# A change to a kernel

A Trainium2 kernel in raw Bass. Each change is traced through the code before it is run; then its result is given, and at the end why.

## The inputs

From the reference program:

~~~python
D_MODEL = 1024
BATCH = 1
SEQ = 256
DEPTH = 2
DEC_BATCH = 8
DEC_SEQ = 1
PAST_LEN = 2048
PAGE_SIZE = 128
D_MIX = D_MODEL
D_CONV = D_MIX // 2
D_LRU = D_MIX - D_CONV
N_LRU_HEADS = 8
LRU_HEAD_DIM = D_LRU // N_LRU_HEADS
SHORT_CONV_W = 3
LRU_CONV_W = 4
LRU_C = 8.0
D_IN = 3 * D_CONV + 2 * D_LRU
N_MEM = 256
N_MEM_HEADS = 4
MEM_HEAD_DIM = D_MODEL // N_MEM_HEADS
D_FF = 2816
N_EXPERTS = 8
TOP_K = 2
D_FF_EXPERT = 1408
N_DENSE = (DEPTH + 1) // 2
N_MOE = DEPTH // 2
EPS = 1e-6
kernel_name = 'hybrid_shortconv_rglru_xattn_moe_step'
~~~

The reference program's inputs, by name, type and shape:

~~~text
x_prompt: float32 [1, 256, 1024]
x_sample: float32 [8, 1, 1024]
state_shortconv: float32 [2, 8, 2, 512]
state_lru_conv: float32 [2, 8, 3, 512]
state_lru_h: float32 [2, 8, 512]
cache_mem_k: float32 [2, 8, 256, 4, 256]
cache_mem_v: float32 [2, 8, 256, 4, 256]
mem_prompt: float32 [1, 256, 1024]
norm_mix: float32 [2, 1024]
w_in: float32 [2, 1024, 2560]
w_short_conv: float32 [2, 3, 512]
w_lru_conv: float32 [2, 4, 512]
b_lru_conv: float32 [2, 512]
w_lru_a: float32 [2, 8, 64, 64]
b_lru_a: float32 [2, 512]
w_lru_x: float32 [2, 8, 64, 64]
b_lru_x: float32 [2, 512]
lru_lambda: float32 [2, 512]
norm_conv_out: float32 [2, 512]
norm_lru_out: float32 [2, 512]
w_mix_out: float32 [2, 1024, 1024]
norm_xattn: float32 [2, 1024]
norm_mem: float32 [2, 1024]
w_q: float32 [2, 1024, 1024]
w_k: float32 [2, 1024, 1024]
w_v: float32 [2, 1024, 1024]
w_o: float32 [2, 1024, 1024]
norm_ffn: float32 [2, 1024]
w_ff_gate: float32 [1, 1024, 2816]
w_ff_up: float32 [1, 1024, 2816]
w_ff_down: float32 [1, 2816, 1024]
w_router: float32 [1, 1024, 8]
w_moe_gate: float32 [1, 8, 1024, 1408]
w_moe_up: float32 [1, 8, 1024, 1408]
w_moe_down: float32 [1, 8, 1408, 1024]
norm_final: float32 [1024]
~~~

## The kernel

This version passes the check below. Parts that the changes do not touch are left out, as marked.

~~~python
import concourse.bass as bass
from concourse import mybir
from contextlib import ExitStack
import numpy as np
D = 1024
KT = D // 128
SEQ, DEC = 256, 8
T = SEQ + DEC
DEPTH = 2
G = 4
NZ = 20
MEM = 256
MT = MEM // 128
# ... lines 14 to 19 left out
RAWS = 4
# ... lines 21 to 28 left out
K_A, IN, V, K_B, MIX, K_C, Q, O = 0, 2, 12, 16, 17, 21, 22, 26
# ... lines 30 to 43 left out
ZL, ZC, ZX, ZG, ZB = 0, 4, 8, 12, 16
# ... lines 45 to 54 left out
def build(nc, x_in, mem_in, pk_in, dense_in, gu_in, down_in, moe_in, lru_in, router_in, cache_in,
# ... lines 56 to 60 left out
    with ctx:
# ... lines 62 to 76 left out
        sml = sb("sml", [128, G, NOC])
        nsp = sb("nsp", [128, DEPTH, 2, G])
        spt = sb("spt", [128, 4, DEPTH, G])
# ... lines 80 to 91 left out
        lru_w = at("lru_w", 32768, [128, 2, G, 128])
# ... lines 93 to 97 left out
        vt = at("vt", 32768, [128, MT, D])
        z = at("z", 40960, [128, NZ, T])
        sq = at("sq", 40960, [128, KT, T])
        xc, rg, ig, av = (at(nm, 62080 + 4224 * i, [128, G, T]) for i, nm in enumerate(("xc", "rg", "ig", "av")))
        th = at("th", 40960, [128, G, T])
        hs = at("hs", 45184, [128, G, T])
# ... lines 104 to 148 left out
        ps = ctx.enter_context(nc.psum_tensor("ps", [128, 8, 512], f32))
        raw_full = [sem(f"raw_full{i}") for i in range(RAWS)]
        spare_full = [sem(f"spare_full{i}") for i in range(2)]
        hi_done, lo_done, pe_done, evac = sem("hi_done"), sem("lo_done"), sem("pe_done"), sem("evac")
# ... lines 153 to 158 left out
        xc_done, gates_mm, gates_act, gate_a, u_w, u_sq = (sem(n) for n in (
            "xc_done", "gates_mm", "gates_act", "lru_a_done", "lru_w_done", "lru_root"))
# ... lines 161 to 168 left out
        n_fold, pool_c, iu_done, sc_done = (sem(n) for n in (
# ... lines 170 to 175 left out
        g_in, g_exp, sp_in, sp_exp, ya_done, gs_cp = (sem(n) for n in (
# ... lines 177 to 203 left out
        def sq_of(name, k):
            n = 0
            for q in NORMS:
                if q == name:
                    return n + k
                n += 1 if q[:2] in ("co", "lo") else 4
        @block.sync
        def _(sp):
# ... lines 212 to 230 left out
            for l in range(DEPTH):
                L = LAYER0[l]
                used = CACHES * l
                first = 0 if l else RAWS
                for j in range(1, first):
                    load(dense_in[l, j], 0, L + j, DW)
                looped(lambda j: dense_in[l, j + first], L + first, O - first, DW)
# ... lines 238 to 240 left out
                sp.wait_ge(pe_done, 2 * (L + K_C) + 2)
# ... lines 242 to 248 left out
                    sp.dma_start(spare[:, c], cache_in[l, 8 + c]).then_inc(spare_full[c], 16)
                for c, held in ((6, 2), (7, 3), (10, 4), (11, 5), (12, 6), (13, 7), (14, 10), (15, 11)):
                    sp.wait_ge(cache_used, used + held + 1)
                    cache(l, c)
                for i in range(4):
                    sp.wait_ge(cache_used, used + 13 + i)
                    k = (L + O + i) % RAWS
                    sp.dma_start(raw[:, k, 0:DW], dense_in[l, O + i]).then_inc(raw_full[k], 16)
                if l == 0:
                    looped(lambda j: gu_in[j], GU0, 22, DW)
                    looped(lambda j: down_in[j], DOWN0, 8, CW)
            for u in range(RAWS):
                load(moe_in[u], 0, MOE0 + u, CW)
            sp.wait_ge(route, 1)
            rounds = sp.value_load(cnt_i[0:1, 0:1], min_val=1, max_val=3)
            with sp.Fori(0, rounds) as r:
                with sp.Fori(0, 3) as p:
                    for u in range(RAWS, RAWS + PAIR_CHUNKS):
                        load(moe_in[p * PAIR_CHUNKS + u], r * 96 + p * 24, MOE0 + u, CW)
                for u in range(72 + RAWS, 96 + RAWS):
                    load(moe_in[u % 96], r * 96, MOE0 + u, CW)
            for j in range(2):
                sp.wait_ge(n_h, nh_of("fin", 4 * j + 4))
                sp.dma_start(y_out[:, 4 * j:4 * j + 4], hf[:, 4 * j:4 * j + 4]).then_inc(s_y, 16)
            sp.wait_ge(s_y, 32)
        @block.gpsimd
        def _(pool):
            fold_chain = Chain(pool, pool_c)
            def fold(name, buf):
                for j in range(3):
                    pool.wait_ge(n_sq, sq_of(name, j + 1))
                    fold_chain(pool.tensor_tensor(buf[:, 2 * j], buf[:, 2 * j], buf[:, 2 * j + 1], ALU.add))
                    fold_chain.wait()
                    if j:
                        ins = pool.tensor_tensor(buf[:, 0], buf[:, 0], buf[:, 2 * j], ALU.add)
                        if j == 1:
                            fold_chain(ins)
                        else:
                            ins.then_inc(n_fold, 1)
            def fold_group(name, buf):
                pool.wait_ge(n_sq, sq_of(name, 1))
                fold_chain(pool.tensor_tensor(buf[:, 0:2], buf[:, 0:2], buf[:, 2:4], ALU.add))
                fold_chain.wait()
                pool.tensor_tensor(buf[:, 0], buf[:, 0], buf[:, 1], ALU.add).then_inc(n_fold, 1)
            pool.memset(ones[:], 1.0).then_inc(consts, 1)
            pool.memset(ident[:], 0.0).then_inc(consts, 1)
            pool.memset(epsb[:], EPS).then_inc(consts, 1)
            pool.wait_ge(consts, 3)
            pool.affine_select(out=ident[:], in_=ident[:], compare_op=ALU.not_equal, fill=1.0, base=0,
                               pattern=[[-1, 128]], channel_multiplier=1).then_inc(consts, 1)
            for l in range(DEPTH):
                L = LAYER0[l]
                if l:
                    pool.wait_ge(pe_done, 2 * L)
                pool.memset(lru_w[:], 0.0).then_inc(lruw_zero, 1)
                pool.wait_ge(lruw_zero, l + 1)
                for m in range(2):
                    for half in range(2):
                        q = slice(64 * half, 64 * half + 64)
                        pool.dma_start(lru_w[q, m, :, q], lru_in[l, m, half]).then_inc(s_lruw, 16)
                pool.wait_ge(evac, L + IN + 6)
# ... lines 310 to 318 stand in the diff
                pool.dma_start(v_out[l], vt[:]).then_inc(s_kv, 16)
                pool.wait_ge(sm_done, l + 1)
                pool.dma_start(small_out[l], sml[:]).then_inc(s_small, 16)
                fold(f"xattn{l}", sq)
                pool.wait_ge(evac, L + K_C + 1)
                pool.dma_start(k_out[l], kt[:]).then_inc(s_kv, 16)
                pool.wait_ge(n_lo, pair_of(f"xattn{l}", 4))
                pool.memset(qm[:], 0.0).then_inc(zeros, 1)
                pool.memset(ptm[:], 0.0).then_inc(zeros, 1)
                if l == DEPTH - 1:
                    pool.wait_ge(s_small, 16 * DEPTH)
                    pool.wait_ge(s_kv, 32 * DEPTH)
                    pool.wait_ge(at_lo, 6 * DEPTH)
                    pool.dma_start(rw[:], router_in).then_inc(s_rw, 16)
                    pool.memset(wr_hi[:].bitcast(f32), 0.0).then_inc(consts, 1)
                    pool.memset(wr_lo[:].bitcast(f32), 0.0).then_inc(consts, 1)
                    pool.iota(iot_i[:], pattern=[[1, 128]], base=0, channel_multiplier=0).then_inc(consts, 1)
                    pool.memset(one_b[:], 1.0).then_inc(consts, 1)
                    pool.memset(valid[:], 1.0).then_inc(consts, 1)
                    pool.memset(ht_hi[:, 2].bitcast(f32), 0.0).then_inc(consts, 1)
                    pool.memset(ht_lo[:, 2].bitcast(f32), 0.0).then_inc(consts, 1)
                    pool.wait_ge(consts, 11)
                    pool.affine_select(out=valid[:, 2], in_=valid[:, 2], compare_op=ALU.is_gt, fill=0.0, base=DEC,
                                       pattern=[[0, E]], channel_multiplier=-1).then_inc(consts, 1)
                    pool.affine_select(out=tri[:], in_=one_b[:], compare_op=ALU.is_gt, fill=0.0, base=0,
                                       pattern=[[1, 128]], channel_multiplier=-1).then_inc(consts, 1)
                fold(f"ffn{l}", sq)
                if l == 0:
                    fold("mix1", sq_d)
        @block.scalar
        def _(act):
            def hi(off, k, s):
                c, w = halves(k)[s]
                m = 2 * k + s
                if s == 0:
                    act.wait_ge(raw_full[k % RAWS], off * (16 // RAWS) + 16 * fills(k))
                if m >= 4:
                    act.wait_ge(pe_done, off * 2 + (m - 3))
                act.activation(whi[m % 4][:, 0:w], raw[:, k % RAWS, c:c + w], ACT.Copy).then_inc(hi_done, 1)
            def step(off, k, body=None, first=False):
                if not first:
                    hi(off, k + 2, 0)
                if body:
                    body()
                if first:
                    hi(off, k + 2, 0)
                hi(off, k + 2, 1)
            def load_table(function):
                act.activation(warm[:], epsb[:], function)
            def square(dst, src):
                act.activation(dst, src, ACT.Square).then_inc(n_sq, 1)
            def root(name, scale):
                w = MEM if name == "mem" else T
                act.wait_ge(n_ss, order[name] + 1)
                act.activation(rt[:, 0:w], ps[:, 4, 0:w], ACT.Sqrt, bias=epsb[:, 0:1], scale=scale).then_inc(n_rt, 1)
            def norm_hi(name, src, dst, ks=range(0, KT, 2)):
                for k in ks:
                    act.wait_ge(n_h, nh_of(name, k + 2))
                    act.activation(dst[:, k:k + 2], src(k), ACT.Copy).then_inc(n_hi, 1)
            def of(buf):
                return lambda k: buf[:, k:k + 2]
            def x_square(k, j, buf):
                def body():
                    act.wait_ge(evac, k + 1)
                    square(buf[:, 2 * j:2 * j + 2], x[:, 2 * j:2 * j + 2])
                return body
            def attn_hi(l, h):
                act.wait_ge(ov_mm, HEADS * l + h + 1)
                act.activation(a_hi[:, HT * h:HT * h + 2, 0:SEQ], ps[:, 2 + h % 2, :].rearrange(
                    "p (a t) -> p a t", a=2), ACT.Copy).then_inc(at_hi, 1)
            act.wait_ge(consts, 4)
            load_table(ACT.Sqrt)
            for j in range(4):
                act.wait_ge(s_mem[j // 2], 16)
                square(sq[:, 2 * j:2 * j + 2, 0:MEM], memn[:, 2 * j:2 * j + 2])
            hi(0, 0, 0)
            hi(0, 0, 1)
            root("mem", 1.0 / D)
            norm_hi("m0", lambda k: hf[:, k:k + 2, 0:MEM], m_hi)
            act.wait_ge(s_x, 16)
            for j in range(4):
                square(sq_x[:, 2 * j:2 * j + 2], x[:, 2 * j:2 * j + 2])
            hi(0, 1, 0)
            hi(0, 1, 1)
            for l in range(DEPTH):
                L = LAYER0[l]
                P = pk[:, l, :]
                step(0, L + K_A, lambda: root(f"mix{l}", 1.0 / D))
                norm_hi(f"mix{l}", of(hf), a_hi)
                step(0, L + K_A + 1)
                def sigmoids(t0):
                    def body():
                        for t in (t0, t0 + 1):
                            act.wait_ge(gates_mm, G * l + t + 1)
                            act.activation(rg[:, t], ps[:, 4 + 2 * (t % 2), 0:T], ACT.Sigmoid,
                                           bias=P[:, PK["b_a"] + t:PK["b_a"] + t + 1]).then_inc(gates_act, 1)
                            act.activation(ig[:, t], ps[:, 5 + 2 * (t % 2), 0:T], ACT.Sigmoid,
                                           bias=P[:, PK["b_x"] + t:PK["b_x"] + t + 1]).then_inc(gates_act, 1)
                    return body
                def decay():
                    act.wait_ge(gates_act, 2 * G * (l + 1))
                    act.wait_ge(sp_ready, 2)
                    for t in range(G):
                        act.activation(av[:, t], rg[:, t], ACT.Exp, scale=nsp[:, l, 0, t:t + 1])
                        act.activation(th[:, t], rg[:, t], ACT.Tanh, scale=nsp[:, l, 1, t:t + 1]).then_inc(gate_a, 1)
                def lru_root():
                    act.wait_ge(u_w, 2 * l + 1)
                    act.activation(th[:], th[:], ACT.Sqrt).then_inc(u_sq, 1)
                def gelu():
                    act.wait_ge(evac, L + IN + 8)
                    act.activation(z[:, ZG:ZG + G], z[:, ZG:ZG + G], ACT.Gelu_apprx_tanh).then_inc(gelu_done, 1)
                    load_table(ACT.Sqrt)
# ... lines 431 to 441 stand in the diff
                    act.wait_ge(u_w, 2 * l + 2)
                    square(ig[:], hs[:])
# ... lines 444 to 453 stand in the diff
                    step(0, L + MIX + j, x_square(L + MIX + j, j, sq))
                root(f"xattn{l}", 1.0 / D)
                load_table(ACT.Exp)
                norm_hi(f"xattn{l}", of(hf), a_hi)
                step(0, L + K_C)
                step(0, L + Q)
                step(0, L + Q + 1)
                def exps(h):
                    act.wait_ge(sc_max, HEADS * l + h + 1)
                    for t in range(2):
                        act.activation(pr[h % 2][:, t], ps[:, 4 + h % 2, t * MEM:(t + 1) * MEM], ACT.Exp,
                                       bias=stat[:, 2 * h + t:2 * h + t + 1],
                                       accum_out=stat[:, 16 + 2 * h + t:17 + 2 * h + t]).then_inc(sc_exp, 1)
                exps(0)
                exps(1)
                attn_hi(l, 0)
                exps(2)
                attn_hi(l, 1)
                exps(3)
                act.wait_ge(ss_max, l + 1)
                act.activation(ps_s[:], ps[:, 0, 0:MEM], ACT.Exp, bias=stat[:, 32:33],
                               accum_out=stat[:, 34:35]).then_inc(ss_exp, 1)
                attn_hi(l, 2)
                hi(0, L + O, 0)
                hi(0, L + O, 1)
                attn_hi(l, 3)
                act.wait_ge(sot_mm, 2 * l + 2)
                for g in range(2):
                    act.activation(a_hi[:, :, SEQ + 4 * g:SEQ + 4 * g + 4], sample_out(g), ACT.Copy).then_inc(at_hi, 1)
                load_table(ACT.Sqrt)
                hi(0, L + O + 1, 0)
                hi(0, L + O + 1, 1)
                for j in range(4):
                    if j < 3 or l == 0:
                        step(0, L + O + j, x_square(L + O + j, j, sq))
                    else:
                        x_square(L + O + 3, 3, sq)()
                root(f"ffn{l}", 1.0 / D)
                norm_hi(f"ffn{l}", of(hf), a_hi)
                if l:
                    step(0, L + O + 3)
                if l == 0:
                    norm_hi("m1", lambda k: hf[:, k:k + 2, 0:MEM], m_hi)
                    act.wait_ge(n_lo, pair_of("m1", 4))
                    def silu(off, k):
                        def body():
                            act.wait_ge(pe_done, off * 2 + (2 * k + 2))
                            act.wait_ge(evac, off + (k - 1))
                            act.activation(sg[k % 2][:], ps[:, 2 * (k % 2), 0:T], ACT.Silu).then_inc(silu_done, 1)
                        return body
                    with act.Fori(0, 5) as i:
                        for u in range(RAWS):
                            step(i * RAWS, GU0 + u, silu(i * RAWS, GU0 + u))
                    for k in range(GU0 + 20, GU0 + 22):
                        step(0, k, silu(0, k))
                    for j in range(8):
                        step(0, DOWN0 + j, x_square(DOWN0 + j, j // 2, sq_d) if j % 2 else None)
            for i in range(6):
                t, half = i // 2, i % 2
                w = TT[t][1]
                for part, dst in enumerate((ht_hi, ht_lo)):
                    act.wait_ge(tk_mm, 2 * i + part + 1)
                    act.activation(dst[0:w, t, half * 512:half * 512 + 512], ps[0:w, 4 + 2 * (i % 2) + part, :],
                                   ACT.Copy).then_inc(tk_cp, 1)
            def gather_hi(n, gs=range(4)):
                for g in gs:
                    act.wait_ge(ga_mm, n * 8 + (2 * g + 1))
                    act.activation(xg_hi[:, 2 * g:2 * g + 2, :], ps[:, 4 + 2 * (g % 2), :].rearrange(
                        "p (a c) -> p a c", a=2), ACT.Copy).then_inc(ga_hi, 1)
# ... lines 523 to 528 left out
            with act.Fori(0, rounds) as r:
                with act.Fori(0, 4) as p:
                    it = r * 4 + p
                    off = r * 96 + p * 24
                    def hidden_hi(e):
                        for b in range(3):
                            w = 512 if b < 2 else 384
                            act.wait_ge(hx_mm, it * 6 + (3 * e + b + 1))
                            act.activation(hx_hi[e][:, 4 * b:4 * b + w // 128].rearrange("p a c -> p (a c)"),
                                           ps[:, 4 + b, 0:w], ACT.Copy).then_inc(hx_h, 1)
                    for e in range(2):
                        for q in range(4):
                            k = MOE0 + 8 * e + 2 * q
                            def silu_q():
                                act.wait_ge(pe_done, off * 2 + (2 * k + 2))
                                act.wait_ge(evac, off + (k - 2))
# ... lines 545 to 547 left out
                            step(off, k, silu_q)
                            step(off, k + 1)
                    for e in range(2):
                        for q in range(4):
                            k = MOE0 + 16 + 4 * e + q
                            def scaled_hi():
                                act.wait_ge(pe_done, off * 2 + (2 * k + 2))
                                if e == 0 and q == 0:
                                    act.wait_ge(gs_cp, it + 1)
                                act.activation(y_part(a_hi, e, q), ps[:, k % 4, 0:DQ], ACT.Copy,
# ... lines 558 to 562 left out
                            step(off, k, scaled_hi)
# ... lines 564 to 569 left out
        def _(dve):
# ... lines 571 to 574 left out
            def lo(off, k, s):
                c, w = halves(k)[s]
                m = 2 * k + s
                dve.wait_ge(hi_done, off * 2 + (m + 1))
                dve.tensor_tensor(wlo[m % 4][:, 0:w], raw[:, k % RAWS, c:c + w], whi[m % 4][:, 0:w].bitcast(f32),
                                  ALU.subtract).then_inc(lo_done, 1)
            def banks(k, w):
                b = 2 * (k % 2)
                return ps[:, b:b + 2, 0:w]
            def step(off, k, read, extra=None, first=None, split=True, late=False):
                if first:
                    first()
                if split and not late:
                    lo(off, k + 2, 0)
                dve.wait_ge(pe_done, off * 2 + (2 * k + 2))
                read().then_inc(evac, 1)
                if extra:
                    dve.wait_ge(evac, off + (k + 1))
                    extra()
                if late:
                    lo(off, k + 2, 0)
                if split:
                    lo(off, k + 2, 1)
# ... lines 598 to 606 left out
            def norm(name, gain, l):
# ... lines 608 to 610 left out
                for k in range(KT):
                    dve.scalar_tensor_tensor(out=hf[:, k], in0=x[:, k], scalar=col(l, gain, k), in1=rstd[:],
                                             op0=ALU.mult, op1=ALU.mult).then_inc(n_h, 1)
# ... lines 614 to 618 left out
            def mem_operand(l):
                if l:
                    dve.wait_ge(n_lo, pair_of("m1", 0))
                for k in range(KT):
                    dve.scalar_tensor_tensor(out=hf[:, k, 0:MEM], in0=memn[:, k], scalar=col(l, "g_mem", k),
                                             in1=rstm[:], op0=ALU.mult, op1=ALU.mult).then_inc(n_h, 1)
# ... lines 625 to 629 left out
            lam = pk[:, :, PK["lam"]:PK["lam"] + G]
            dve.scalar_tensor_tensor(out=spt[:, 0], in0=lam, scalar=-1.0, in1=lam, op0=ALU.mult,
                                     op1=ALU.max).then_inc(sp_in, 1)
            lo(0, 0, 0)
            lo(0, 0, 1)
# ... lines 635 to 638 left out
            lo(0, 1, 0)
            lo(0, 1, 1)
            def softplus():
                dve.wait_ge(sp_exp, 1)
                chain(dve.tensor_scalar(spt[:, 2], spt[:, 1], 2.0, None, ALU.add))
                chain.wait()
                chain(dve.reciprocal(spt[:, 3], spt[:, 2]))
                chain.wait()
                chain(dve.tensor_tensor(spt[:, 0], spt[:, 1], spt[:, 3], ALU.mult))
                chain.wait()
                chain(dve.tensor_tensor(spt[:, 1], spt[:, 0], spt[:, 0], ALU.mult))
                chain.wait()
                chain(dve.tensor_scalar(spt[:, 2], spt[:, 1], 1.0 / 19, None, ALU.mult))
                for c in range(17, 1, -2):
                    chain.wait()
                    chain(dve.scalar_tensor_tensor(out=spt[:, 2], in0=spt[:, 2], scalar=1.0 / c, in1=spt[:, 1],
                                                   op0=ALU.add, op1=ALU.mult))
                chain.wait()
                chain(dve.scalar_tensor_tensor(out=spt[:, 2], in0=spt[:, 2], scalar=1.0, in1=spt[:, 0],
                                               op0=ALU.add, op1=ALU.mult))
                chain(dve.tensor_scalar(spt[:, 3], lam, -1.0, 0.0, ALU.mult, ALU.max))
                chain.wait()
                chain(dve.scalar_tensor_tensor(out=spt[:, 2], in0=spt[:, 2], scalar=2.0, in1=spt[:, 3],
                                               op0=ALU.mult, op1=ALU.add))
                chain.wait()
                for i, c in enumerate((-8.0, 8.0)):
                    dve.tensor_scalar(nsp[:, :, i, :], spt[:, 2], c, None, ALU.mult).then_inc(sp_ready, 1)
            for l in range(DEPTH):
                L = LAYER0[l]
                st_lc = pk[:, l, PK["st_lc"]:PK["st_lc"] + 96].rearrange("p (t k) -> p t k", t=G)
                st_sc = pk[:, l, PK["st_sc"]:PK["st_sc"] + 64].rearrange("p (t k) -> p t k", t=G)
                st_h = pk[:, l, PK["st_h"]:PK["st_h"] + 32].rearrange("p (t k) -> p t k", t=G)
                def keys(j, k, **kw):
                    step(0, k, lambda: dve.tensor_copy(kt[:, 2 * j:2 * j + 2], banks(k, MEM)), **kw)
                keys(0, L + K_A)
                norm(f"mix{l}", "g_mix", l)
                keys(1, L + K_A + 1)
                def small(name, w, src, shift=0):
                    c = OC[name] + shift
                    return dve.tensor_copy(sml[:, :, c:c + w], src)
                def conv_tap(dst, src, name, state, taps, tap):
                    chain.wait()
                    s = taps - 1 - tap
                    for t in range(G):
                        w = col(l, name, 4 * tap + t)
                        chain(dve.scalar_tensor_tensor(out=dst[:, t, s:SEQ], in0=src[:, t, 0:SEQ - s], scalar=w,
                                                       in1=dst[:, t, s:SEQ], op0=ALU.mult, op1=ALU.add))
                        c = 8 * tap
                        chain(dve.scalar_tensor_tensor(out=dst[:, t, SEQ:T], in0=state[:, t, c:c + 8], scalar=w,
                                                       in1=dst[:, t, SEQ:T], op0=ALU.mult, op1=ALU.add))
                xl, cx, sc = z[:, ZL:ZL + G], z[:, ZC:ZC + G], z[:, ZX:ZX + G]
                def lru_conv_base():
                    for t in range(G):
                        chain(dve.tensor_scalar(xc[:, t], xl[:, t], col(l, "w_lc", 12 + t), col(l, "b_lc", t),
                                                ALU.mult, ALU.add))
                    conv_tap(xc, xl, "w_lc", st_lc, 4, 2)
                def lru_conv_end():
                    conv_tap(xc, xl, "w_lc", st_lc, 4, 0)
                    chain.wait()
                    if l:
                        dve.wait_ge(s_small, 16)
                    small("p_lc", 3, z[:, ZL:ZL + G, SEQ - 3:SEQ]).then_inc(xc_done, 1)
                def lru_states():
                    chain(small("s_lc", 16, st_lc[:, :, 8:24]))
# ... lines 703 to 708 stand in the diff
                    dve.scalar_tensor_tensor(out=th[:], in0=rg[:], scalar=1.0, in1=th[:], op0=ALU.add,
                                             op1=ALU.mult).then_inc(u_w, 1)
                def short_conv():
                    dve.wait_ge(cx_done, l + 1)
                    for t in range(G):
                        chain(dve.tensor_scalar(sc[:, t], cx[:, t], col(l, "w_sc", 8 + t), None, ALU.mult))
                    conv_tap(sc, cx, "w_sc", st_sc, 3, 1)
                def short_conv_end():
                    conv_tap(sc, cx, "w_sc", st_sc, 3, 0)
                    chain.wait()
                    chain(small("p_sc", 2, z[:, ZC:ZC + G, SEQ - 2:SEQ]))
                    small("s_sc", 8, z[:, ZC:ZC + G, SEQ:T], 8).then_inc(sc_done, 1)
                def recurrence():
                    dve.wait_ge(u_sq, l + 1)
                    dve.wait_ge(iu_done, l + 1)
                    dve.wait_ge(sc_done, l + 1)
                    chain(dve.tensor_tensor(ig[:], ig[:], th[:], ALU.mult))
                    chain(dve.tensor_tensor(hs[:, :, SEQ:T], av[:, :, SEQ:T], st_h, ALU.mult))
                    chain.wait()
                    for t in range(G):
                        chain(dve.tensor_tensor_scan(hs[:, t, 0:SEQ], av[:, t, 0:SEQ], ig[:, t, 0:SEQ], 0.0,
                                                     ALU.mult, ALU.add))
                    chain(dve.tensor_tensor(hs[:, :, SEQ:T], hs[:, :, SEQ:T], ig[:, :, SEQ:T], ALU.add))
                    chain.wait()
                    chain(small("p_h", 1, hs[:, :, SEQ - 1:SEQ]))
                    small("s_h", 8, hs[:, :, SEQ:T]).then_inc(sm_done, 1)
                    dve.wait_ge(gelu_done, l + 1)
                    dve.wait_ge(sm_done, l + 1)
                    chain.wait()
                    dve.tensor_tensor(hs[:], hs[:], z[:, ZG:ZG + G], ALU.mult).then_inc(u_w, 1)
                def group_norm(name, src, gain):
                    root_reciprocal(name)
                    for k in range(G):
                        dve.scalar_tensor_tensor(out=src[:, k], in0=src[:, k], scalar=col(l, gain, k), in1=rstd[:],
                                                 op0=ALU.mult, op1=ALU.mult).then_inc(n_h, 1)
# ... lines 744 to 755 stand in the diff
                    group_norm(f"lo{l}", hs, "g_lo")
# ... lines 757 to 768 stand in the diff
                for j in range(4):
                    step(0, L + MIX + j, lambda: add_x(L + MIX + j, j))
                keys(3, L + K_C, first=lambda: norm(f"xattn{l}", "g_x", l))
                for j in range(4):
                    step(0, L + Q + j, lambda: dve.tensor_scalar(qt[:, 2 * j:2 * j + 2], banks(L + Q + j, T),
                                                                  1.0 / 16, None, ALU.mult), split=j < 2)
                dve.wait_ge(evac, L + O)
                dve.wait_ge(zeros, 2 * l + 1)
                for h in range(HEADS):
                    ins = dve.tensor_copy(
                        qm[:].rearrange("p j b c -> p j (b c)")[:, HT * h:HT * h + HT, 8 * h:8 * h + 232:33],
                        qt[:, HT * h:HT * h + HT, SEQ:T])
                    if h < HEADS - 1:
                        chain(ins)
                ins.then_inc(qm_ready, 1)
                def score_max(h):
                    dve.wait_ge(sc_mm, HEADS * l + h + 1)
                    chain(dve.tensor_reduce(stat[:, 8 + 2 * (h % 2):10 + 2 * (h % 2)],
                                            ps[:, 4 + h % 2, :].rearrange("p (t m) -> p t m", t=2), AX.X, ALU.max))
                    chain.wait()
                    dve.tensor_scalar(stat[:, 2 * h:2 * h + 2], stat[:, 8 + 2 * (h % 2):10 + 2 * (h % 2)], -1.0, None,
                                      ALU.mult).then_inc(sc_max, 1)
                def normalised(h):
                    dve.wait_ge(sc_exp, 2 * (HEADS * l + h) + 2)
                    chain(dve.reciprocal(stat[:, 24 + 2 * h:26 + 2 * h], stat[:, 16 + 2 * h:18 + 2 * h]))
                    chain.wait()
                    for t in range(2):
                        ins = dve.tensor_scalar(pr[h % 2][:, t], pr[h % 2][:, t], stat[:, 24 + 2 * h + t:25 + 2 * h + t],
                                                None, ALU.mult)
                    ins.then_inc(sc_nrm, 1)
                def turned(h):
                    dve.wait_ge(pt_mm, HEADS * l + h + 1)
                    dve.tensor_copy(ptr[h % 2][:], ps[:, 6 + h % 2, :].rearrange("p (m t) -> p m t", m=2))\
                       .then_inc(pt_cp, 1)
                def attn_lo(h):
                    dve.wait_ge(at_hi, 6 * l + h + 1)
                    dve.tensor_tensor(a_lo[:, HT * h:HT * h + 2, 0:SEQ],
                                      ps[:, 2 + h % 2, :].rearrange("p (a t) -> p a t", a=2),
                                      a_hi[:, HT * h:HT * h + 2, 0:SEQ].bitcast(f32), ALU.subtract).then_inc(at_lo, 1)
                score_max(0)
                score_max(1)
                for h in range(2):
                    normalised(h)
                    turned(h)
                    score_max(h + 2)
                    attn_lo(h)
                normalised(2)
                dve.wait_ge(cache_used, CACHES * l + 8)
                chain(dve.tensor_reduce(stat[:, 33:34], ps[:, 0, 0:MEM], AX.X, ALU.max))
                chain.wait()
                dve.tensor_scalar(stat[:, 32:33], stat[:, 33:34], -1.0, None, ALU.mult).then_inc(ss_max, 1)
                turned(2)
                normalised(3)
                dve.wait_ge(ss_exp, l + 1)
                chain(dve.reciprocal(stat[:, 35:36], stat[:, 34:35]))
                chain.wait()
                dve.tensor_scalar(ps_s[:], ps_s[:], stat[:, 35:36], None, ALU.mult).then_inc(ss_nrm, 1)
                dve.wait_ge(zeros, 2 * l + 2)
                dve.wait_ge(st_mm, l + 1)
                for r in range(4):
# ... lines 829 to 836 left out
                lo(0, L + O, 0)
# ... lines 838 to 843 left out
                lo(0, L + O, 1)
                for s in range(2):
                    lo(0, L + O + 1, s)
                for j in range(4):
                    step(0, L + O + j, lambda: add_x(L + O + j, j),
# ... lines 849 to 858 left out
                if l == 0:
# ... lines 860 to 863 left out
                    def gated(off, j, last=False):
                        k = GU0 + j
                        lo(off, k + 2, 0)
                        dve.wait_ge(silu_done, off + (j + 1))
                        dve.tensor_tensor(hff[k % 2][:], sg[k % 2][:], ps[:, 2 * (k % 2) + 1, 0:T],
                                          ALU.mult).then_inc(evac, 1)
                        lo(off, k + 2, 1)
                        dve.wait_ge(evac, off + (k + 1))
# ... lines 872 to 884 left out
                    for j in range(8):
                        k = DOWN0 + j
                        step(0, k, lambda: dve.tensor_tensor(x[:, j, :], x[:, j, :], ps[:, 2 * (k % 2), 0:T], ALU.add))
# ... lines 888 to 908 left out
            for m in (m1, m2):
                chain(dve.tensor_tensor(m[:], m[:], valid[:], ALU.mult))
# ... lines 911 to 913 left out
            chain(dve.scalar_tensor_tensor(out=rk[:, :, 3], in0=ps[:, 2, 0:3 * E].rearrange("p (i e) -> p i e", i=3),
                                           scalar=1.0, in1=msk[:], op0=ALU.add, op1=ALU.mult))
# ... lines 916 to 944 left out
            chain(dve.tensor_tensor(gt[:, :, 2], gt[:, :, 1], gt[:, :, 3], ALU.mult))
            chain.wait()
            chain(dve.tensor_tensor(m1[:], m1[:], gt[:, :, 3:4].to_broadcast([128, 3, E]), ALU.mult))
            chain(dve.tensor_tensor(m2[:], m2[:], gt[:, :, 2:3].to_broadcast([128, 3, E]), ALU.mult))
# ... lines 949 to 954 left out
            with dve.Fori(0, rounds) as r:
                with dve.Fori(0, 4) as p:
# ... lines 957 to 970 left out
                    for e in range(2):
                        for q in range(4):
                            k = MOE0 + 8 * e + 2 * q
                            lo(off, k + 2, 0)
                            lo(off, k + 2, 1)
                            lo(off, k + 3, 0)
                            dve.wait_ge(m_silu, it * 8 + (4 * e + q + 1))
                            dve.wait_ge(pe_done, off * 2 + (2 * k + 4))
                            dve.tensor_tensor(hm[:, q * GQ:(q + 1) * GQ], sgm[:, q % 2], ps[:, (k + 1) % 4, 0:GQ],
                                              ALU.mult).then_inc(evac, 2)
                            lo(off, k + 3, 1)
# ... lines 982 to 993 left out
                    for e in range(2):
                        for q in range(4):
                            k = MOE0 + 16 + 4 * e + q
                            lo(off, k + 2, 0)
                            dve.wait_ge(y_h, it * 8 + (4 * e + q + 1))
                            dve.scalar_tensor_tensor(out=y_part(a_lo, e, q), in0=ps[:, k % 4, 0:DQ],
                                                     scalar=gs[:, e:e + 1], in1=y_part(a_hi, e, q).bitcast(f32),
                                                     op0=ALU.mult, op1=ALU.subtract).then_inc(evac, 1)
                            if 2 <= 4 * e + q < 6:
                                gather_lo(it + 1, (4 * e + q - 2,))
                            lo(off, k + 2, 1)
# ... lines 1005 to 1010 left out
        def _(pe):
            def mm3(out, w_hi, w_lo, m_hi_, m_lo_, first, last):
                pe.matmul(out, w_hi, m_hi_, start=first, stop=False)
                pe.matmul(out, w_hi, m_lo_, start=False, stop=False)
                return pe.matmul(out, w_lo, m_hi_, start=False, stop=last)
            def chunk(off, k, body):
                if not isinstance(off, int) or k >= 2:
                    pe.wait_ge(evac, off + (k - 1))
                for s in range(2):
                    pe.wait_ge(lo_done, off * 2 + (2 * k + s + 1))
                    body(k, s).then_inc(pe_done, 1)
            def chunks(k0, count, body):
                with pe.Fori(0, count // 2) as i:
                    for u in range(2):
                        chunk(i * 2, k0 + u, body)
# ... lines 1026 to 1030 left out
            def proj(m_h, m_l, w, beside=None):
                def body(k, s):
                    for i in range(KT):
                        if beside and s == 0 and i == 4:
                            beside()
                        last = slab(k, s, i, m_h, m_l, w)
                    return last
                return body
            def first_chunk(k, name, m_h, m_l, w):
                pe.wait_ge(lo_done, 2 * k + 2)
                if k >= 2:
                    pe.wait_ge(evac, k - 1)
                for p in range(4):
                    pe.wait_ge(n_lo, pair_of(name, p + 1))
                    for s in range(2):
                        for i in (2 * p, 2 * p + 1):
                            last = slab(k, s, i, m_h, m_l, w)
                        if p == 3:
                            last.then_inc(pe_done, 1)
# ... lines 1050 to 1089 left out
            for l in range(DEPTH):
# ... lines 1091 to 1093 left out
                def gates(t):
                    if t >= 2:
                        pe.wait_ge(gates_act, 2 * G * l + 2 * t - 2)
# ... lines 1097 to 1099 left out
                def beside_v(fn):
                    def body(k, s):
                        if s == 1:
                            fn()
                        return values(k, s)
                    return body
# ... lines 1106 to 1113 left out
                first_chunk(L + IN, f"mix{l}", a_hi, a_lo, T)
                chunks(L + IN + 1, 4, by_a)
# ... lines 1116 to 1119 left out
                chunk(0, L + IN + 5, by_a)
                gates(2)
                gates(3)
                chunks(L + IN + 6, 4, by_a)
                chunk(0, L + V, values)
                chunk(0, L + V + 1, values)
                chunk(0, L + V + 2, beside_v(lambda: group_sum(f"co{l}", xc)))
                chunk(0, L + V + 3, beside_v(lambda: group_sum(f"lo{l}", ig)))
                chunk(0, L + K_B, by_m)
# ... lines 1129 to 1167 left out
                def outputs(h):
# ... lines 1169 to 1171 left out
                    for d in range(HT):
                        for m in range(MT):
                            last = pe.matmul(ps[:, 2 + h % 2, d * SEQ:(d + 1) * SEQ],
                                             vt[:, m, h * 256 + d * 128:h * 256 + d * 128 + 128], ptr[h % 2][:, m],
# ... lines 1176 to 1191 left out
                pe.wait_ge(evac, L + O)
# ... lines 1193 to 1234 left out
            pe.wait_ge(evac, MOE0)
# ... lines 1236 to 1289 left out
            with pe.Fori(0, rounds) as r:
                with pe.Fori(0, 4) as p:
                    it = r * 4 + p
                    off = r * 96 + p * 24
                    def expert_chunk(k, body, e):
                        pe.wait_ge(evac, off + (k - 3))
                        for s in range(2):
                            pe.wait_ge(lo_done, off * 2 + (2 * k + s + 1))
                            body(k, s, e).then_inc(pe_done, 1)
# ... lines 1299 to 1313 left out
                    def turn(e):
# ... lines 1315 to 1319 left out
                        pe.wait_ge(evac, off + (MOE0 + 8 * e + 8))
# ... lines 1321 to 1326 left out
                    def scatter(f0, f1):
                        for f in range(f0, f1):
                            if f % 2 == 0:
                                pe.wait_ge(evac, off + (MOE0 + 21 + f // 2))
# ... lines 1331 to 1376 left out
def kernel(**inputs):
    import concourse.bacc as bacc
    from concourse.bass_utils import run_bass_kernel_spmd as run
# ... lines 1380 to 1416 left out
    lru = np.stack([a["w_lru_a"], a["w_lru_x"]], axis=1).reshape(DEPTH, 2, G, 2, 64, 64).transpose(0, 1, 3, 4, 2, 5)
# ... lines 1418 to 1422 left out
    outs = dict(y_out=(128, KT, T), k_out=(DEPTH, 128, KT, MEM), v_out=(DEPTH, 128, MT, D),
                small_out=(DEPTH, 128, G, NOC))
# ... lines 1425 to 1429 left out
    r = run(nc, [ins], core_ids=[0]).results[0]
# ... lines 1431 to 1440 left out
~~~

## The check

Each version is built for the chip and then run in the instruction-level simulator with its race detector on. The run must end, and the outputs must be finite and agree with the reference within bounds. A version can fail by a data race, a semaphore race, a deadlock, NaN or inf, wrong values, a read of memory that it has not written, or a refusal by the build. The simulator fills memory that was never written with NaN and refuses most reads of bytes that still belong to an earlier tile.

## Change 1, to the kernel above

~~~diff
--- before.py
+++ after.py
@@ -310,9 +310,6 @@
                 pool.tensor_tensor(z[:, ZC:ZC + G], z[:, ZC:ZC + G], z[:, ZX:ZX + G], ALU.mult).then_inc(cx_done, 1)
                 pool.wait_ge(gates_act, 2 * G * (l + 1))
                 pool.tensor_tensor(ig[:], ig[:], xc[:], ALU.mult).then_inc(iu_done, 1)
-                pool.wait_ge(evac, L + V)
-                pool.wait_ge(sc_done, l + 1)
-                pool.tensor_tensor(z[:, ZX:ZX + G], z[:, ZX:ZX + G], z[:, ZB:ZB + G], ALU.mult).then_inc(ya_done, 1)
                 fold_group(f"co{l}", xc)
                 fold_group(f"lo{l}", ig)
                 pool.wait_ge(evac, L + V + 4)
@@ -431,11 +428,29 @@
                 def softplus_exp():
                     act.wait_ge(sp_in, 1)
                     act.activation(spt[:, 1], spt[:, 0], ACT.Exp, scale=-1.0).then_inc(sp_exp, 1)
+                def evicted(k, dst, w):
+                    b = 2 * (k % 2)
+                    act.wait_ge(pe_done, 2 * k + 2)
+                    act.activation(dst, ps[:, b:b + 2, 0:w], ACT.Copy).then_inc(evac, 1)
+                def projected(j, body):
+                    def run():
+                        evicted(L + IN + j, z[:, 2 * j:2 * j + 2, :], T)
+                        if body:
+                            body()
+                    return run
+                def valued(j, body=None):
+                    def run():
+                        if body:
+                            body()
+                        evicted(L + V + j, vt[:, :, j * 256:j * 256 + 256], 256)
+                    return run
                 do = {2: softplus_exp if l == 0 else None, 5: sigmoids(0), 6: sigmoids(2), 7: decay, 8: gelu}
+                act.wait_ge(evac, L + IN)
                 for j in range(10):
-                    step(0, L + IN + j, do.get(j))
+                    step(0, L + IN + j, projected(j, do.get(j)))
                 def ya_square():
                     act.wait_ge(ya_done, l + 1)
+                    act.wait_ge(iu_done, l + 1)
                     square(xc[:], z[:, ZX:ZX + G])
                 def yb_square():
                     root(f"co{l}", 1.0 / 512)
@@ -444,10 +459,12 @@
                 def group_roots():
                     norm_hi(f"g{l}", lambda k: z[:, ZX + k:ZX + k + 2], a_hi, (0, 2))
                     root(f"lo{l}", 1.0 / 512)
-                step(0, L + V, lru_root, True)
-                step(0, L + V + 1, ya_square, True)
-                step(0, L + V + 2, yb_square)
-                step(0, L + V + 3, group_roots)
+                lru_root()
+                step(0, L + V, valued(0))
+                ya_square()
+                step(0, L + V + 1, valued(1))
+                step(0, L + V + 2, valued(2, yb_square))
+                step(0, L + V + 3, valued(3, group_roots))
                 norm_hi(f"g{l}", lambda k: hs[:, k - G:k - G + 2], a_hi, (4, 6))
                 step(0, L + K_B)
                 for j in range(4):
@@ -703,6 +720,8 @@
                     chain(small("s_lc", 8, z[:, ZL:ZL + G, SEQ:T], 16))
                     chain(small("s_sc", 8, st_sc[:, :, 8:16]))
                 def lru_input():
+                    dve.wait_ge(sc_done, l + 1)
+                    dve.tensor_tensor(sc, sc, z[:, ZB:ZB + G], ALU.mult).then_inc(ya_done, 1)
                     dve.wait_ge(gate_a, G * (l + 1))
                     chain(dve.tensor_tensor(rg[:], av[:], av[:], ALU.mult))
                     chain.wait()
@@ -744,12 +763,16 @@
                 extras = {1: lru_conv_base, 2: lambda: conv_tap(xc, xl, "w_lc", st_lc, 4, 1), 3: lru_conv_end,
                           4: lru_states, 5: softplus if l == 0 else None, 7: short_conv,
                           8: short_conv_end, 9: lru_input}
+                def beside(k, extra=None, first=None):
+                    if first:
+                        first()
+                    lo(0, k + 2, 0)
+                    if extra:
+                        dve.wait_ge(evac, k + 1)
+                        extra()
+                    lo(0, k + 2, 1)
                 for j in range(10):
-                    step(0, L + IN + j, lambda: dve.tensor_copy(z[:, 2 * j:2 * j + 2, :], banks(L + IN + j, T)),
-                         extras.get(j))
-                def value(j, **kw):
-                    step(0, L + V + j, lambda: dve.tensor_copy(vt[:, :, j * 256:j * 256 + 256],
-                                                                banks(L + V + j, 256)), **kw)
+                    beside(L + IN + j, extras.get(j))
                 def lru_norm():
                     for j in range(2):
                         lo_pair(f"g{l}", j, z[:, ZX + 2 * j:ZX + 2 * j + 2], a_hi, a_lo)
@@ -757,12 +780,13 @@
                 def lru_lo():
                     for j in range(2):
                         lo_pair(f"g{l}", 2 + j, hs[:, 2 * j:2 * j + 2], a_hi, a_lo)
-                value(0, extra=recurrence)
-                value(1)
-                value(2)
+                beside(L + V, recurrence)
+                beside(L + V + 1)
+                beside(L + V + 2)
                 group_norm(f"co{l}", sc, "g_co")
-                value(3, first=lru_norm)
+                beside(L + V + 3, first=lru_norm)
                 lru_lo()
+                dve.wait_ge(evac, L + K_B)
                 keys(2, L + K_B)
                 def add_x(k, j):
                     return dve.tensor_tensor(x[:, 2 * j:2 * j + 2], x[:, 2 * j:2 * j + 2], banks(k, T), ALU.add)
~~~

### Trace

1. Hunks in order.
- Pool loses the product z[ZX]*z[ZB], its waits on evac L+V and sc_done, and the ya_done increment.
- ACT gains `evicted`: it copies banks 2*(k%2) and +1 to z or vt and increments evac. It adds a wait on evac L+IN, and `ya_square` also waits on iu_done.
- ACT runs `lru_root` and `ya_square` outside the V steps. The other two V bodies come before their evictions.
- DVE's `lru_input` waits on sc_done, forms the product and increments ya_done.
- DVE's z and vt copies become `beside`, which only makes lo halves and runs extras. A wait on evac L+K_B precedes `keys(2, ...)`.

2. Can evac be raised by two engines at once? DVE's `keys(0)` and `keys(1)` raise it to L+2, which is L+IN. ACT's `act.wait_ge(evac, L + IN)` comes before its first increment. ACT then adds ten for IN and four for V, reaching L+16 = L+K_B. DVE adds nothing in that span, and `dve.wait_ge(evac, L + K_B)` stands before `keys(2, ...)` makes L+17. In layer 1 ACT waits again for both keys. Every evac value has one producer, so no semaphore race arises here.

3. Do the PSUM banks match? `b = 2 * (k % 2)` is DVE's own `banks` rule. For k=L+IN, `evicted` waits pe_done 2k+2, both halves. PE's chunk k+2 waits evac k+1 before reusing the pair. A middle case, k=L+IN+5: ACT waits 2k+2 and chunk L+IN+7 waits evac L+IN+6. At the last, V+3, chunk K_C waits evac K_B, which is the fourteenth increment. ACT reads PSUM and writes SBUF in fp32, which is legal; w is 264 or 256, inside a bank.

4. Does the IN loop deadlock?
- j=0: ACT issues hi(L+4,0), evicts chunk L+2, then issues hi(L+4,1). DVE's lo halves follow on hi_done.
- j=3: DVE waits evac L+6, given by ACT's eviction, finishes xc and raises xc_done. Lo(L+7,1) follows. PE's gate calls 0 and 1 are partly left out, but nothing in them is changed.
- j=5: ACT evicts chunk 5, then sigmoids release gates(2) and gates(3), which come after chunk 5 on PE. Chunk 6 then proceeds.
- j=7: decay needs sp_ready. DVE's j=5 softplus needs evac L+8 and sp_exp from ACT's j=2, both earlier.
- j=9: DVE waits evac L+12, sc_done and gate_a. ACT's `lru_root` waits u_w only after its hi halves for L+13 are issued. No cycle closes.

5. V steps. ACT's hi(L+V+2,0) waits pe_done 2(L+V)+1. That chunk uses lo halves made at DVE j=8 and evac L+V-1, both available. `recurrence` waits evac L+V+1 from `valued(0)`, u_sq from the earlier `lru_root`, iu_done and gelu_done. `ya_square` has no dependence on recurrence. At V+2, the co group sum sits before half 1, and its fold needs the square issued before V+1. ACT then takes the co root, waits u_w 2l+2, squares hs, and evicts. At V+3, DVE's co norm needs n_rt, already raised; ACT's `norm_hi` needs that n_h; DVE's `lru_norm` needs this n_hi and then the lo root. PE's V+3 needs evac V+2 and lo V+3, plus the lo fold. DVE asks lo(V+5,0) after `lru_norm`, and PE does not need it before V+5. The order terminates.

6. Aliases of z. z spans 40960 to 62080; th covers rows 0-3 and hs rows 4-7. Can ACT's tanh write th while DVE's `lru_states` still reads row data in layer 1, where sp_ready is already 2? Before, evac came from DVE after that read. Now `evicted(L+IN+7)` waits pe_done for chunk L+IN+7, whose lo halves DVE makes in `beside(L+IN+5)`, after the j=4 extra in a strict FIFO. That lo_done chain orders the read before the tanh. hs is written by DVE after its own sc_done wait and the Pool's cx_done.

7. Older bytes under z: sq covers rows 0-7. ACT's mix root waited on n_ss, and first_chunk waits all four n_lo pairs before pe_done, so norm readers are finished. The placement of several other aliased buffers is left out; all DVE work before those lo pairs is ordered through the same path.

8. vt shares 32768 with lru_w. The gate matmuls precede chunk L+V on PE, and `evicted(L+V)` waits for that chunk. Layer 0's v_out DMA reads vt: the printed Pool code shows no s_kv wait before layer 1's lru_w memset, only `pe_done, 2 * L`. Any wait that protected that memset must therefore lie before pe_done 2L, a point ACT has also passed. The wait itself is in lines left out. Pool's new v_out DMA waits evac L+V+4, now ACT's fourth V copy.

9. Moved product. ZB rows 16-19 come from j=8 and 9; `beside` waits evac L+IN+10 before `lru_input`. sc is final by `chain.wait()` in `short_conv_end`, and sc_done is waited again. Pool's earlier read of ZX ended at cx_done. Both inputs and output start at partition 0. The old Pool order also protected xc: Pool reads xc in the ig product, and ACT then overwrites xc. The added `act.wait_ge(iu_done, l + 1)` closes that. DVE's co norm later rereads sc, ordered by ya_done, the square, the fold, n_ss and n_rt.

10. Same-engine reads on ACT: gelu reads rows 12-15 from j=6 and 7, and `act.wait_ge(evac, L + IN + 8)` covers both writes, as j=8's copy is not needed. The Trainium skill's "VectorE: DVE Perf Modes" page warns that a read right behind the same engine's write can be stale with no semaphore between them; here a semaphore stands. Pool's cx product waits evac L+IN+6, covering rows 0-11.

11. Names: `value` is used nowhere else in the printed DVE code, and `projected(j, ...)` binds j per call. Squares still come in co, then lo order, so the n_sq counts hold.

12. No fault is found. The riskiest access is ACT's th write over rows DVE was reading, closed by PE's `pe.wait_ge(lo_done, off * 2 + (2 * k + s + 1))`; next is xc, closed by the iu_done wait. The remaining risk lies in aliases whose offsets are left out. The forecast is a pass.

Verdict before the run: it passes the check (chance of passing: 83 in 100).

### Result

The version passed the check.

## Why change 1 passed

A near version failed with a data race:

~~~text
RaceCondition: Single-core race (core 0)
WRITE(xc_60) without proper synchronization with prior op READ(xc_60) which is Pool instruction #16, but this WRITE is only synchronized with Pool instructions through #15.
Prior Instruction I-827 :  PL TensorTensor wait:S[gates_act]>=8 out=[dt.float32@ig_62_set:[[1056, 128], [1, 1056]]] in=[dt.float32@ig_62_set:[[1056, 128], [1, 1056]], dt.float32@xc_60_set:[[1056, 128], [1, 1056]]] op=AluOpType.mult  update:S[lru_gated_input]++1
[cut]
~~~

From that version to this one:

~~~diff
--- before.py
+++ after.py
@@ -451,4 +451,5 @@
                 def ya_square():
                     act.wait_ge(ya_done, l + 1)
+                    act.wait_ge(iu_done, l + 1)
                     square(xc[:], z[:, ZX:ZX + G])
                 def yb_square():
~~~

The easiest place to break is `xc`. Pool reads it in `pool.tensor_tensor(ig[:], ig[:], xc[:], ALU.mult).then_inc(iu_done, 1)`, and ACT overwrites it in `square(xc[:], z[:, ZX:ZX + G])`. Before the change, Pool raised `ya_done` from a later product on its own queue, so ACT's `act.wait_ge(ya_done, l + 1)` also ordered the square behind that read. The change moves the product to DVE. DVE raises `ya_done` after waiting on `sc_done`, which says nothing about Pool's read. The passing version keeps the order with `act.wait_ge(iu_done, l + 1)`.

The near version lacks exactly that line. Its message names the read, Pool instruction I-827, the TensorTensor with `ig` and `xc` inputs, and says the write is synchronized only through Pool instruction #15 while the read is #16. The cut message does not print the writer; it is likely the square, since the added line stands directly before it. The semaphore printed as `lru_gated_input` fits `iu_done`.

The deciding rule comes from the code and the message: a semaphore orders a reader on another engine only if its increment follows that read. Behaviour on the chip was not run.

The trace in hindsight. The forecast was right. Step 9 decided it: it saw that the old Pool order had protected `xc`, and closed the gap with the `iu_done` wait. One detail in step 3 is false: chunk `K_C` (21) does not wait for evac `K_B`. The chunk that reuses the bank pair of V+3 is L+MIX (17), and it is that chunk which waits for evac L+16, so the conclusion stands. The other recounts hold: fourteen ACT increments take `evac` from L+2 to L+16, and `hi(L+V+2,0)` waits for 2(L+V)+1. Step 12 ranked the `th` rows above `xc`, while the near run shows that the `xc` wait is needed. Steps 4, 7 and 8 leaned partly on left-out lines: the gate body, other aliases, and the wait guarding `lru_w`. The pass settles those doubts for the simulator only.

To carry over. When a product moves to another engine along with its semaphore increment, check which earlier reads on the old engine that increment also covered, and find the wait that now orders each later overwrite behind them.
